# Two transformer blocks with latent, sparse and compressed attention, MoE, MLP

A Trainium2 kernel in raw Bass, and a series of changes to it. Each change is traced through the code, then its result is given.

The residual stream sits transposed in `xT`, eight tiles of 128 features by 512 tokens, and `plan` numbers every tensor-engine group of the two blocks in advance. Group g writes `bank[g % BANKS]` and adds one to `mm_done` on its last matmul; the engine that empties the bank adds one to `freed[g % BANKS]`, which `g_free` and `g_read` wait on (the closing `tp_out` groups raise `s_ct` instead). Weights stream by DMA through a ring of four slots, each with its own `loaded` semaphore. In each normalisation `act` squares the tiles, `pe` sums them with a matmul against `ones`, `act` takes the square root, and `dve` applies the reciprocal and the gain, counted by `s_sq`, `s_std` and `s_h`. The scalar stream also holds `tap` calls, each of which copies a buffer to DRAM and waits on `s_dbg` for that copy.

## The inputs

The reference program's inputs, by name, type and shape:

~~~text
x: float32 [1, 512, 1024]
c: float32 [1, 1024]
positions: int32 [1, 512]
w_ada: float32 [1, 1024, 6144]
b_ada: float32 [1, 6144]
g_mix: float32 [1, 1024]
w_in: float32 [1, 1024, 4000]
g_q: float32 [1, 256]
w_uq: float32 [1, 256, 768]
g_kv: float32 [1, 128]
w_uk: float32 [1, 128, 512]
w_uv: float32 [1, 128, 512]
rel_bias: float32 [1, 8, 513]
w_oa: float32 [1, 512, 1024]
w_ob: float32 [1, 512, 1024]
w_out: float32 [1, 1024, 1024]
g_ffn: float32 [1, 1024]
w_rg: float32 [1, 1024, 4]
b_rg: float32 [1, 4]
w_re: float32 [1, 1024, 32]
b_re: float32 [1, 32]
w_gate: float32 [1, 32, 1024, 256]
w_up: float32 [1, 32, 1024, 256]
w_down: float32 [1, 32, 256, 1024]
g_final: float32 [1024]
g_attn_2: float32 [2, 1024]
g_mlp_2: float32 [2, 1024]
w_up_2: float32 [2, 1024, 4096]
w_down_2: float32 [2, 4096, 1024]
rel_bias_2: float32 [32, 8]
a_w_in_2: float32 [1, 1024, 456]
a_g_q_lat_2: float32 [1, 256]
a_g_kv_lat_2: float32 [1, 128]
a_g_k_idx_2: float32 [1, 64]
a_w_uq_2: float32 [1, 256, 8, 128]
a_w_q_idx_2: float32 [1, 256, 8, 64]
a_w_uk_2: float32 [1, 128, 8, 128]
a_w_uv_2: float32 [1, 128, 8, 128]
a_w_o_2: float32 [1, 1024, 1024]
g_kv_shared_2: float32 [1024]
w_kv_shared_2: float32 [1024, 1536]
cmp_pos_k_2: float32 [32, 128]
cmp_pos_v_2: float32 [32, 128]
cmp_w1_k_2: float32 [4096, 256]
cmp_w2_k_2: float32 [256, 128]
cmp_w1_v_2: float32 [4096, 256]
cmp_w2_v_2: float32 [256, 128]
b_w_in_2: float32 [1, 1024, 1048]
b_w_o_2: float32 [1, 1024, 1024]
g_final_2: float32 [1024]
~~~

## The kernel

This version passes the check below. Parts that the changes do not touch are left out, as marked.

~~~python
from contextlib import ExitStack
import numpy as np
import concourse.bass as bass
from concourse import mybir
ALU = mybir.AluOpType
ACT = mybir.ActivationFunctionType
F32 = mybir.dt.float32
I32 = mybir.dt.int32
AXX = mybir.AxisListType.X
P = 128
T = 512
D = 1024
KD = D // P
NT = T // P
H = 8
NOPE, ROPE, QK, VD = 64, 32, 96, 64
QL, KVL = 256, 128
NE, FF = 32, 256
NG = 4
DFF = 4096
TOPK = 128
NCMP, CSTR, CLEN = 31, 16, 32
NEG = -1e30
TAKEN = -3e38
EPS = 1e-6
BANKS = 8
SLOTS = 4
SLOTW = 4352
TOEW = 640
TWO_PI = float(2 * np.pi)
# ... lines 31 to 33 left out
MAGIC = float(1.5 * 2 ** 23)
PI = 3.1415925
VROWS = {}
# ... lines 37 to 42 left out
VN = _at
ATTS = ("mla", "ca", "dsa", "slc", "win")
ITEMS = H * NT
def plan():
    G, at = {}, [0]
    W, chunks = {}, []
    def group(name, n=1):
        G[name] = at[0]
        at[0] += n
    def chunk(name, ndma=1):
        W[name] = len(chunks)
        chunks.append([ndma, at[0] - 1])
    def attention(a):
        G[a] = at[0]
        for s in range(ITEMS + 3):
            if s < ITEMS:
                group((a, "S", s))
            if 0 <= s - 2 < ITEMS:
                group((a, "T", s - 2))
            if 0 <= s - 3 < ITEMS:
                group((a, "V", s - 3))
    def ffn(name, n, up, down):
        G[name] = at[0]
        def au(e):
            at[0] += 4
            chunk((name, "U", e), up)
        def dn(e):
            at[0] += 8
            chunk((name, "D", e), down)
        au(0)
        for i in range(n // 2 - 1):
            au(2 * i + 1)
            dn(2 * i)
            au(2 * i + 2)
            dn(2 * i + 1)
        au(n - 1)
        dn(n - 2)
        dn(n - 1)
# ... lines 81 to 114 left out
        chunk(("o_w", c), 2)
    for c in range(2):
        group(("out", c), 4)
        chunk(("out_w", c))
    group("norm_ffn")
    group("router")
    chunk("router_w", 2)
    group("combT")
    ffn("moe", NE, 2, 1)
    group("norm_first")
    group("norm_attn0")
    group("dlat", 5)
    chunk("d_in", 2)
    group("norm_cq")
    group("norm_ckv")
    group("norm_kidx")
    group("dq", H)
    group("qidx", 4)
    chunk("d_uq", 2)
# ... lines 134 to 174 left out
    group("norm_mlp1")
    ffn("mlp1", 8, 1, 1)
    group("norm_final")
    group("tp_out", 2 * NT)
    value, count = [], [0] * SLOTS
    for n, (ndma, _) in enumerate(chunks):
        count[n % SLOTS] += 16 * ndma
        value.append(count[n % SLOTS])
    return G, W, [last for _, last in chunks], value
NORMS = (("mix", 8), ("q", 2), ("kv", 1), ("ffn", 8), ("first", 8), ("attn0", 8), ("cq", 2), ("ckv", 1), ("kidx", 1),
         ("mlp0", 8), ("kvs", 8), ("attn1", 8), ("mlp1", 8), ("final", 8))
def two_block_kernel(nc, a, out):
    G, W, W_LAST, W_VALUE = plan()
    NB = {}
    tiles_before = 0
    for k, (n, t) in enumerate(NORMS):
        NB[n] = (k, tiles_before, t)
        tiles_before += t
    with ExitStack() as ctx:
        def sb(name, shape, dt=F32):
            return ctx.enter_context(nc.sbuf_tensor(name, shape, dt))
        def sem(name):
            return ctx.enter_context(nc.semaphore(name))
# ... lines 198 to 213 left out
        vecT = sb("vecT", [P, P])
        silu_c = sb("silu_c", [P, KD])
        modT = sb("modT", [P, 48])
        scale1 = sb("scale1", [P, KD])
        scale2 = sb("scale2", [P, KD])
        rot = sb("rotate_half", [P, ROPE])
        inv_freq = sb("inv_freq", [P, 1])
        stat = sb("stat", [P, 3, 3])
        posT = sb("posT", [P, 2, CLEN])
        g_first = sb("g_first", [P, KD])
        small = sb("small", [P, 512])
        bank = [ctx.enter_context(nc.psum_tensor(f"bank{i}", [P, 512], F32)) for i in range(BANKS)]
        mm_done = sem("mm_done")
        freed = [sem(f"bank_freed{i}") for i in range(BANKS)]
        loaded = [sem(f"weights_loaded{i}") for i in range(SLOTS)]
        s_const = sem("constants_made")
        s_maskmade = sem("mask_steps")
        s_x = sem("x_loaded")
        s_vec = sem("vectors_loaded")
# ... lines 233 to 270 left out
        rv_dram = nc.dram_tensor("reversed_bias", (H, TOEW), F32, kind="Internal").ap()
        rv2_dram = nc.dram_tensor("reversed_bias2", (H, TOEW), F32, kind="Internal").ap()
        toe_dram = nc.dram_tensor("bias_by_place", (H, P, T), F32, kind="Internal").ap()
        toe2_dram = nc.dram_tensor("bias2_by_place", (H, P, T), F32, kind="Internal").ap()
        comb_dram = nc.dram_tensor("combine_rows", (NE, T), F32, kind="Internal").ap()
        def ar(off, *shape, rows=P):
            n = int(np.prod(shape))
            v = arena[0:rows, off:off + n]
# ... lines 279 to 292 left out
        r_off = [6144]
        def rsmall(*shape):
            v = ar(r_off[0], *shape)
            r_off[0] += int(np.prod(shape))
            return v
# ... lines 298 to 319 left out
        def col(name, j=0, n=1):
            return vecT[:, VROWS[name] + j:VROWS[name] + j + n]
        def ws(c, shape, off=0):
            n = shape[0] * shape[1]
            return ring[:, c % SLOTS, off:off + n].rearrange("p (a b) -> p a b", a=shape[0])
        def done(g, it=0):
            return g + 1 + 24 * it
        def psum(g):
            return bank[g % BANKS]
        table1, table1_T = ar(13824, 513, rows=H), ar(14340, 3 * H)
        def att_shape(s):
            return s // NT, s % NT, (s % NT + 1) * P
# ... lines 332 to 356 left out
        def att_rows(kind, h):
            return slice(64 * (h % 2), 64 * (h % 2) + 64) if kind in ("mla", "ca") else slice(0, P)
        def att_out(kind, h, qt):
            q = slice(qt * P, qt * P + P)
            if kind in ("mla", "ca"):
                return (o_a if kind == "mla" else o_b)[att_rows(kind, h), h // 2, q]
            return (o_lat if kind == "dsa" else o_n)[:, h, q]
        ATT_BASE = {k: n * ITEMS for n, k in enumerate(ATTS)}
        ATT_SCALE = {"mla": QK ** -0.5, "ca": 64 ** -0.5, "dsa": 1.0, "slc": 1.0, "win": 1.0}
        def g_free(eng, g, it=0):
            if g >= BANKS:
                eng.wait_ge(freed[g % BANKS], g // BANKS + 3 * it)
        def g_read(eng, g, it=0):
            eng.wait_ge(freed[g % BANKS], g // BANKS + 1 + 3 * it)
        def w_ready(eng, c, it=0):
            per = W_VALUE[c + SLOTS] - W_VALUE[c] if not isinstance(it, int) else 0
            eng.wait_ge(loaded[c % SLOTS], W_VALUE[c] + (per * it if per else 0))
# ... lines 374 to 389 left out
            def slot(c):
                if c >= SLOTS:
                    sp.wait_ge(mm_done, done(W_LAST[c - SLOTS]))
                return c
# ... lines 394 to 399 left out
            def kt(w, c0=0, n=None):
                n = w.shape[1] - c0 if n is None else n
                return w[:, c0:c0 + n].rearrange("(k p) n -> p k n", p=P)
# ... lines 403 to 448 left out
            def one(w, e):
                return w[e] if isinstance(e, int) else w[bass.ds(e, 1)].rearrange("a k n -> (a k) n")
            def moe_up(e, c):
                v = ws(c, (KD, 2 * FF))
                return [(v[:, :, 0:FF], one(a["w_gate"][0], e).rearrange("(k p) n -> p k n", p=P)),
                        (v[:, :, FF:2 * FF], one(a["w_up"][0], e).rearrange("(k p) n -> p k n", p=P))]
            def moe_down(e, c):
                return [(ws(c, (FF // P, D)), one(a["w_down"][0], e).rearrange("(k p) n -> p k n", p=P))]
# ... lines 457 to 471 left out
                def up(b, c):
                    cols = up_w[:, 512 * b:512 * b + 512] if isinstance(b, int) else up_w[:, bass.ds(b * 512, 512)]
                    return [(ws(c, (KD, 512)), cols.rearrange("(k p) n -> p k n", p=P))]
                def down(b, c):
                    rows = down_w[512 * b:512 * b + 512, :] if isinstance(b, int) else down_w[bass.ds(b * 512, 512), :]
                    return [(ws(c, (4, D)), rows.rearrange("(k p) n -> p k n", p=P))]
# ... lines 478 to 498 left out
            def link(ins):
                ins.then_inc(s_g, 1)
                chain[0] += 1
                pool.wait_ge(s_g, chain[0])
# ... lines 503 to 566 left out
        def _(pe):
            next_group = [0]
            def begin(g, it=0):
                g_free(pe, g, it)
                return psum(g)
            def tile(g, dst, pairs, it=0, fresh=True):
# ... lines 573 to 576 left out
                return last
            def norm(name, tiles, rows=P):
                k, base, nt = NB[name]
                g = G["norm_" + name]
                g_free(pe, g)
                for j in range(nt):
                    pe.wait_ge(s_sq, base + j + 1)
                    last = pe.matmul(psum(g)[:, :], ones[0:rows, :], tiles[j], start=(j == 0), stop=(j == nt - 1))
                last.then_inc(mm_done, 1)
            def h_ready(name):
                k, base, nt = NB[name]
                pe.wait_ge(s_h, base + nt)
            def attention(kind):
                base = ATT_BASE[kind]
                for s in range(ITEMS + 3):
                    if s < ITEMS:
                        h, qt, n = att_shape(s)
                        g = G[(kind, "S", s)]
                        g_free(pe, g)
                        pe.matmul(psum(g)[:, 0:n], att_q(kind, h, qt), att_k(kind, h, n), start=True, stop=True)\
                            .then_inc(mm_done, 1)
                    if 0 <= s - 2 < ITEMS:
                        i = s - 2
                        h, qt, n = att_shape(i)
                        g = G[(kind, "T", i)]
                        g_free(pe, g)
                        pe.wait_ge(s_norm, base + i + 1)
                        for kt in range(qt + 1):
                            last = pe.transpose(psum(g)[:, kt * P:kt * P + P],
                                                sbuf_p[:, (base + i) % 3, kt * P:kt * P + P], ident[:, :])
                        last.then_inc(mm_done, 1)
                    if 0 <= s - 3 < ITEMS:
                        i = s - 3
                        h, qt, n = att_shape(i)
                        g = G[(kind, "V", i)]
                        g_free(pe, g)
                        g_read(pe, G[(kind, "T", i)])
                        for kt in range(qt + 1):
                            last = pe.matmul(psum(g)[att_rows(kind, h), 0:P], att_v(kind, h, kt),
                                             sbuf_pt[:, (base + i) % 2, kt * P:kt * P + P],
                                             start=(kt == 0), stop=(kt == qt))
                        last.then_inc(mm_done, 1)
            def ffn(name, n, up_k, down_k, hidden, s_hidden):
                kper = down_k
                def au(e, par, g, c, it):
                    w_ready(pe, c, it)
                    w = ws(c, (KD, 512))
                    for m in range(4):
                        tile(g + m, psum(g + m)[:, :],
                             [(w[:, k, up_k[m]:up_k[m] + P], hT[:, k, :]) for k in range(KD)], it)\
                            .then_inc(mm_done, 1)
                def dn(e, par, g, c, it):
                    w_ready(pe, c, it)
                    w = ws(c, (kper, D))
                    pe.wait_ge(s_hidden, kper * e + kper)
                    for j in range(KD):
                        tile(g + j, psum(g + j)[:, :],
                             [(w[:, f, j * P:j * P + P], hidden[:, par, f, :]) for f in range(kper)], it)\
                            .then_inc(mm_done, 1)
                ffn_schedule(pe, name, n, au, dn)
# ... lines 637 to 642 left out
            pe.wait_ge(s_x, 16 * NT)
            for j in range(KD):
                g = G["tp_x"] + j
                for t in range(NT):
                    last = pe.transpose(psum(g)[:, t * P:t * P + P], x_tok[:, t, j * P:j * P + P], ident[:, :])
                last.then_inc(mm_done, 1)
            pe.wait_ge(s_vec, 16 * 14)
            g = G["vec"]
            pe.transpose(begin(g)[:, 0:VN], vec_in[0:VN, :], ident[0:VN, 0:VN]).then_inc(mm_done, 1)
            pe.wait_ge(s_misc, 16 * 9)
            g = G["pos"]
            begin(g)
            for n in range(2):
                last = pe.transpose(psum(g)[:, n * CLEN:n * CLEN + CLEN], small[0:CLEN, n * P:n * P + P],
                                    ident[0:CLEN, 0:CLEN])
            last = pe.transpose(psum(g)[:, 2 * CLEN:2 * CLEN + KD], small[0:KD, 384:512], ident[0:KD, 0:KD])
            last.then_inc(mm_done, 1)
            g = G["toe2"]
            table = small[0:32, 256:264]
            begin(g)
            pe.matmul(psum(g)[0:H, :], table, arena[0:32, 15000:15512], start=True, stop=True).then_inc(mm_done, 1)
            begin(g + 1)
            pe.matmul(psum(g + 1)[0:H, 0:128], table, arena[0:32, 15512:15640], start=True, stop=True)\
                .then_inc(mm_done, 1)
            g = G["table_T"]
# ... lines 668 to 773 left out
                            [(hT[:, k, t * P:t * P + P], w[:, k, :]) for k in range(KD)], fresh=False)
            last.then_inc(mm_done, 1)
            g = G["combT"]
            pe.wait_ge(s_rt, 1)
            begin(g)
            for t in range(NT):
                last = pe.transpose(psum(g)[0:NE, t * P:t * P + P], combine[:, t, :], ident[:, :])
            last.then_inc(mm_done, 1)
            ffn("moe", NE, (0, FF, P, FF + P), 2, e_hid, s_hid)
            norm("first", [hT[:, j, :] for j in range(KD)])
            norm("attn0", [hT[:, j, :] for j in range(KD)])
            h_ready("attn0")
            c = W["d_in"]
            w = ws(c, (KD, 520))
            w_ready(pe, c)
            g = G["dlat"]
            for m in range(4):
                tile(g + m, psum(g + m)[:, :], [(w[:, k, m * P:m * P + P], hT[:, k, :]) for k in range(KD)])\
                    .then_inc(mm_done, 1)
# ... lines 793 to 845 left out
            for h in range(H):
                g = G["o_up"] + h
                tile(g, psum(g)[:, :], [(w_v[:, h, :], o_lat[:, h, :])]).then_inc(mm_done, 1)
            for h in range(H):
                g_read(pe, G["o_up"] + h)
# ... lines 851 to 868 left out
            for n, name in enumerate("kv"):
# ... lines 870 to 872 left out
                for m in range(2):
                    g = G[("cmp1", name)] + m
                    tile(g, psum(g)[:, 0:62],
                         [(ws(W[("cmp1_w", name, j // 16)], (16, 256))[:, j % 16, m * P:m * P + P],
                           cmp_blk[:, n, j, :]) for j in range(CLEN)]).then_inc(mm_done, 1)
            c = W["cmp2_w"]
            w_ready(pe, c)
# ... lines 880 to 955 left out
        def _(act):
            def vec(name, ap, n):
                act.dma_start(vec_in[VROWS[name]:VROWS[name] + n, :], ap.rearrange("(a b) -> a b", b=P))\
                    .then_inc(s_vec, 16)
# ... lines 960 to 972 left out
            for n in range(2):
                act.dma_start(vec_in[r:r + 1, 64 * n:64 * n + 64], a["a_g_k_idx_2"][0:1, :]).then_inc(s_vec, 16)
            act.dma_start(small[0:CLEN, 0:P], a["cmp_pos_k_2"]).then_inc(s_misc, 16)
            act.dma_start(small[0:CLEN, P:2 * P], a["cmp_pos_v_2"]).then_inc(s_misc, 16)
            act.dma_start(small[0:32, 256:264], a["rel_bias_2"]).then_inc(s_misc, 16)
            act.dma_start(arena[0:32, 15000:15000 + TOEW], a["bucket_onehot"]).then_inc(s_misc, 16)
            act.dma_start(rot[64:96, :], a["rotate"]).then_inc(s_misc, 16)
            act.dma_start(inv_freq[64:96, :], a["inv_freq"]).then_inc(s_misc, 16)
            act.dma_start(sbuf_s[64:96, 0, :].bitcast(I32), bass.AP(a["positions"].tensor, 0, [[0, ROPE], [1, T]]))\
                .then_inc(s_misc, 16)
            act.dma_start(small[0:KD, 384:512], a["g_final"].rearrange("(a b) -> a b", b=P)).then_inc(s_misc, 16)
            act.dma_start(table1, a["rel_bias"][0]).then_inc(s_misc, 16)
            act.dma_start(rbias[:, 0:4], bass.AP(a["b_rg"].tensor, 0, [[0, P], [1, 4]])).then_inc(s_ropein, 16)
            act.dma_start(rbias[:, 4:36], bass.AP(a["b_re"].tensor, 0, [[0, P], [1, 32]])).then_inc(s_ropein, 16)
            def evac(g, dst, src=None, scale=1.0, it=0, func=ACT.Copy):
                act.wait_ge(mm_done, done(g, it))
                act.activation(dst, psum(g)[:, :] if src is None else src, func, scale=scale)\
                    .then_inc(freed[g % BANKS], 1)
            def norm(name, src, sq, dst_free=True):
                for s, q in zip(src, sq):
                    act.activation(q, s, ACT.Square).then_inc(s_sq, 1)
                g = G["norm_" + name]
                g_read(act, g)
                act.activation(rtmp[:, :], rtmp[:, :], ACT.Sqrt).then_inc(s_std, 1)
            def full_norm(name):
                act.wait_ge(mm_done, G["norm_" + name])
                norm(name, [xT[:, j, :] for j in range(KD)], [hT[:, j, :] for j in range(KD)])
            s_dbg = sem("dbg")
            dn_ = [0]
            def tap(name, ap):
                t = nc.dram_tensor("dbg_" + name, [int(v) for v in ap.shape], F32, kind="Internal").ap()
                act.dma_start(t, ap).then_inc(s_dbg, 16)
                dn_[0] += 16
                act.wait_ge(s_dbg, dn_[0])
            def attention(kind, pt_free=None):
                base = ATT_BASE[kind]
                for s in range(ITEMS + 3):
                    if s < ITEMS:
                        i = base + s
                        h, qt, n = att_shape(s)
                        act.wait_ge(s_score, i + 1)
                        if s >= 3:
                            act.wait_ge(mm_done, done(G[(kind, "T", s - 3)]))
                        act.activation(sbuf_p[:, i % 3, 0:n], sbuf_s[:, i % 2, 0:n], ACT.Exp,
                                       bias=stat[:, i % 3, 0:1], accum_out=stat[:, i % 3, 1:2]).then_inc(s_exp, 1)
                    if 0 <= s - 2 < ITEMS:
                        j = s - 2
                        h, qt, n = att_shape(j)
                        if j >= 2:
                            act.wait_ge(mm_done, done(G[(kind, "V", j - 2)]))
                        g = G[(kind, "T", j)]
                        evac(g, sbuf_pt[:, (base + j) % 2, 0:n], psum(g)[:, 0:n])
                    if 0 <= s - 3 < ITEMS and kind not in ("slc", "win"):
                        j = s - 3
                        h, qt, n = att_shape(j)
                        g = G[(kind, "V", j)]
                        evac(g, att_out(kind, h, qt), psum(g)[att_rows(kind, h), 0:P])
# ... lines 1030 to 1033 left out
            g = G["toe2"]
            act.wait_ge(mm_done, done(g + 1))
            rv2 = sbuf_p[0:H, 0:2, :].rearrange("p a b -> p (a b)")
            evac(g, rv2[:, 0:512], psum(g)[0:H, :])
# ... lines 1038 to 1064 left out
            norm("q", [lat_raw[:, j, :] for j in range(2)], [lat_sq[:, j, :] for j in range(2)])
            act.wait_ge(s_h, NB["q"][1] + 2)
            norm("kv", [lat_raw[:, 2, :]], [lat_sq[:, 2, :]])
            for h in range(H):
# ... lines 1069 to 1078 left out
            attention("ca")
            for c in range(2):
                if c == 1:
                    act.wait_ge(s_mrg, 4)
                for n, dst in (("a", sig_a), ("b", sig_b)):
                    for m in range(4):
                        evac(G[("gate" + n, c)] + m, dst[:, m, :], func=ACT.Sigmoid)
            for m in range(8):
                g_read(act, G[("out", m // 4)] + m % 4)
            tap("oa", o_a[:, :, :]); tap("ob", o_b[:, :, :]); tap("x1", xT[:, :, :])
            full_norm("ffn")
            act.wait_ge(s_rt_sub, 1)
            act.activation(r_all[:, :, :], r_all[:, :, :], ACT.Exp).then_inc(s_a, 1)
            act.wait_ge(s_rt_sub, 2)
            act.activation(r_sel[:, :, :], r_sel[:, :, :], ACT.Exp).then_inc(s_a, 1)
            g = G["combT"]
            evac(g, combT[:, :], psum(g)[0:NE, :])
            g_read(act, g)
            act.dma_start(comb_dram, combT[:, :]).then_inc(s_cst, 16)
            def moe_au(e, par, g, c, it):
                for f in range(2):
                    act.wait_ge(mm_done, done(g + 2 * f, it))
                    if not (isinstance(e, int) and e < 2):
                        act.wait_ge(s_hid, 2 * e - 2)
                    act.activation(e_silu[:, par, f, :], psum(g + 2 * f)[:, :], ACT.Silu)\
                        .then_inc(freed[(g + 2 * f) % BANKS], 1)
            def nothing(e, par, g, c, it):
                pass
            g0 = G["moe"]
            moe_au(0, 0, g0, 0, 0)
            moe_au(1, 1, g0 + 4, 0, 0)
            moe_au(2, 0, g0 + 16, 0, 0)
            with act.Fori(1, NE // 2 - 1) as i:
                moe_au(2 * i + 1, 1, g0 + 4, 0, i)
                moe_au(2 * i + 2, 0, g0 + 16, 0, i)
            moe_au(NE - 1, 1, g0 + 4 + 24 * (NE // 2 - 1), 0, 0)
            for j in range(KD):
                g_read(act, G["norm_first"] - KD + j)
            full_norm("first")
            act.wait_ge(s_h, NB["first"][1] + KD)
            tap("x2", xT[:, :, :])
            full_norm("attn0")
            g = G["dlat"]
            for m in range(4):
                evac(g + m, d_raw[:, m, :])
            for m in range(4):
                g_read(act, g + m)
            norm("cq", [d_raw[:, j, :] for j in range(2)], [d_sq[:, j, :] for j in range(2)])
            act.wait_ge(s_h, NB["cq"][1] + 2)
            norm("ckv", [d_raw[:, 2, :]], [d_sq[:, 2, :]])
            act.wait_ge(s_h, NB["ckv"][1] + 1)
            norm("kidx", [d_raw[0:64, 3, :]], [d_sq[0:64, 3, :]])
            act.wait_ge(s_h, NB["kidx"][1] + 1)
            for h in range(H):
                evac(G["dq"] + h, dq[:, h, :])
# ... lines 1134 to 1142 left out
                if n >= 2:
                    act.wait_ge(s_iacc, n - 1)
                k = (n // H + 2) * P
                evac(g, sbuf_s[:, n % 2, 0:k], psum(g)[:, 0:k], func=ACT.Relu)
            attention("dsa")
            for h in range(H):
                evac(G["o_up"] + h, o_dsa[:, h, :])
            for m in range(8):
                g_read(act, G[("d_o", m // 4)] + m % 4)
            tap("x3", xT[:, :, :]); tap("olat", o_lat[:,:,:]); tap("sel", sel_neg[:,:,:])
            full_norm("mlp0")
            for j in range(KD):
                g_read(act, G["norm_kvs"] - KD + j)
            tap("x4", xT[:, :, :])
            full_norm("kvs")
            for m in range(4):
                evac(G[("kvs", 0)] + m, cmp_raw[:, m, :])
            for n, kd, vd in ((1, k_slc, v_slc), (2, k_win, v_win)):
                for m in range(2):
                    evac(G[("kvs", n)] + m, kd[:, m, :])
                for t in range(NT):
                    g = G[("kvs", n)] + 2 + t
                    evac(g, vd[:, t, :], psum(g)[:, 0:256])
# ... lines 1166 to 1176 left out
            g = G["ngate"]
            act.wait_ge(mm_done, done(g))
            act.activation(n_gate[:, :, :], psum(g)[:, 0:96].rearrange("p (a b) -> p a b", a=NT), ACT.Sigmoid)\
                .then_inc(freed[g % BANKS], 1)
            for qt in range(NT):
                act.wait_ge(s_csub, qt + 1)
                act.activation(c_sc[:, :, :], c_sc[:, :, :], ACT.Exp).then_inc(s_cexp, 1)
                for half in range(2):
                    g = G[("cT", qt)] + half
                    if qt >= 1:
                        act.wait_ge(mm_done, done(G[("cV", qt - 1)] + half))
                    evac(g, c_pT[0:NCMP, 4 * half:4 * half + 4, :].rearrange("p a b -> p (a b)"),
                         psum(g)[0:NCMP, :])
                for half in range(2):
                    g = G[("cV", qt)] + half
                    evac(g, o_n[:, 4 * half:4 * half + 4, qt * P:qt * P + P],
                         psum(g)[:, :].rearrange("p (a b) -> p a b", a=4))
            attention("slc")
            attention("win")
            for m in range(8):
                g_read(act, G[("n_o", m // 4)] + m % 4)
            tap("x5", xT[:, :, :]); tap("kc", kcT[:,:,:]); tap("vc", vc[0:31,:,:])
            full_norm("mlp1")
            for j in range(KD):
                g_read(act, G["norm_final"] - KD + j)
            full_norm("final")
        @block.vector
        def _(dve):
            chain = [0]
            def link(ins):
                ins.then_inc(s_v, 1)
                chain[0] += 1
                dve.wait_ge(s_v, chain[0])
            def evac(g, dst, src=None, it=0):
                dve.wait_ge(mm_done, done(g, it))
                dve.tensor_copy(dst, psum(g)[:, :] if src is None else src).then_inc(freed[g % BANKS], 1)
            def norm(name, src, dst, gain, shift=None, n=D):
                k, base, nt = NB[name]
                g = G["norm_" + name]
                dve.wait_ge(mm_done, done(g))
                dve.tensor_scalar(rtmp[:, :], psum(g)[:, :], 1.0 / n, EPS, ALU.mult, ALU.add)\
                    .then_inc(freed[g % BANKS], 1)
                dve.wait_ge(s_std, k + 1)
                link(dve.reciprocal(rstd[:, :], rtmp[:, :]))
                for j in range(nt):
                    ins = dve.scalar_tensor_tensor(out=dst[j], in0=src[j], scalar=gain(j), in1=rstd[:, :],
                                                   op0=ALU.mult, op1=ALU.mult)
                    if shift is None:
                        ins.then_inc(s_h, 1)
                if shift is None:
                    dve.wait_ge(s_h, base + nt)
                else:
                    link(ins)
                    for j in range(nt):
                        dve.tensor_scalar(dst[j], dst[j], shift(j), None, ALU.add).then_inc(s_h, 1)
            def full_norm(name, gain, shift=None):
                norm(name, [xT[:, j, :] for j in range(KD)], [hT[:, j, :] for j in range(KD)], gain, shift)
            def attention(kind):
                base, scale = ATT_BASE[kind], ATT_SCALE[kind]
                for s in range(ITEMS + 3):
                    if s < ITEMS:
                        i = base + s
                        h, qt, n = att_shape(s)
                        g = G[(kind, "S", s)]
                        dve.wait_ge(mm_done, done(g))
                        if i >= 2:
                            dve.wait_ge(s_exp, i - 1)
                        bias = (chunk_mask if kind == "mla" else toe[:, h, :])[:, T - n:T]
                        if kind == "dsa" and qt:
                            m = h * 3 + qt - 1
                            dve.wait_ge(s_bm, m + 1)
                            bias = bms[m % 2][:, 0:n]
                        dve.scalar_tensor_tensor(out=sbuf_s[:, i % 2, 0:n], in0=psum(g)[:, 0:n], scalar=scale,
                                                 in1=bias, op0=ALU.mult, op1=ALU.add)\
                            .then_inc(freed[g % BANKS], 1)
                        g_read(dve, g)
                        dve.tensor_reduce(stat[:, i % 3, 0:1], sbuf_s[:, i % 2, 0:n], AXX, ALU.max, negate=True)\
                            .then_inc(s_score, 1)
                    if 0 <= s - 1 < ITEMS:
                        j = s - 1
                        i = base + j
                        h, qt, n = att_shape(j)
                        dve.wait_ge(s_exp, i + 1)
                        dve.reciprocal(stat[:, i % 3, 2:3], stat[:, i % 3, 1:2]).then_inc(s_rcp, 1)
                        dve.wait_ge(s_rcp, i + 1)
                        if kind in ("slc", "win"):
                            gate = n_gate[:, qt, 3 * h + (1 if kind == "slc" else 2):
                                          3 * h + (2 if kind == "slc" else 3)]
                            dve.tensor_scalar(sbuf_p[:, i % 3, 0:n], sbuf_p[:, i % 3, 0:n], stat[:, i % 3, 2:3],
                                              gate, ALU.mult, ALU.mult).then_inc(s_norm, 1)
                        else:
                            dve.tensor_scalar(sbuf_p[:, i % 3, 0:n], sbuf_p[:, i % 3, 0:n], stat[:, i % 3, 2:3],
                                              None, ALU.mult).then_inc(s_norm, 1)
                    if 0 <= s - 3 < ITEMS and kind in ("slc", "win"):
                        j = s - 3
                        h, qt, n = att_shape(j)
                        g = G[(kind, "V", j)]
                        dve.wait_ge(mm_done, done(g))
                        o = att_out(kind, h, qt)
                        dve.tensor_tensor(o, psum(g)[:, 0:P], o, ALU.add).then_inc(freed[g % BANKS], 1)
            def add_to_x(g, j, it=0, gate=None):
                dve.wait_ge(mm_done, done(g, it))
                if gate is None:
                    ins = dve.tensor_tensor(xT[:, j, :], psum(g)[:, :], xT[:, j, :], ALU.add)
                else:
                    ins = dve.scalar_tensor_tensor(out=xT[:, j, :], in0=psum(g)[:, :], scalar=gate,
                                                   in1=xT[:, j, :], op0=ALU.mult, op1=ALU.add)
                ins.then_inc(freed[g % BANKS], 1)
            for j in range(0, KD, 2):
                evac(G["tp_x"] + j, xT[:, j, :])
            g = G["vec"]
            evac(g, vecT[:, 0:VN], psum(g)[:, 0:VN])
            g = G["pos"]
            dve.wait_ge(mm_done, done(g))
            link(dve.tensor_copy(posT[:, :, :], psum(g)[:, 0:2 * CLEN].rearrange("p (a b) -> p a b", a=2)))
            dve.tensor_copy(g_first[:, :], psum(g)[:, 2 * CLEN:2 * CLEN + KD]).then_inc(freed[g % BANKS], 1)
            dve.wait_ge(s_misc, 16 * 9)
            r = slice(64, 96)
            ang, k_, red = sbuf_p[r, 2, :], rstd[r, :], sbuf_pt[r, 0, :]
            link(dve.tensor_copy(ang, sbuf_s[r, 0, :].bitcast(I32)))
            link(dve.tensor_scalar(ang, ang, inv_freq[r, 0:1], None, ALU.mult))
            link(dve.tensor_scalar(k_, ang, float(1 / TWO_PI), MAGIC, ALU.mult, ALU.add))
            link(dve.tensor_scalar(k_, k_, MAGIC, None, ALU.subtract))
            for cc in (C1, C2, C3):
                link(dve.scalar_tensor_tensor(out=ang, in0=k_, scalar=-cc, in1=ang, op0=ALU.mult, op1=ALU.add))
            link(dve.tensor_scalar(red, ang, -PI, PI, ALU.max, ALU.min))
# ... lines 1303 to 1308 left out
            for c in range(12):
                g = G[("mod", c)]
                dve.wait_ge(mm_done, done(g))
                dve.tensor_tensor(modT[:, 4 * c:4 * c + 4], psum(g)[:, 0:4], col("b_ada", 4 * c, 4), ALU.add)\
                    .then_inc(freed[g % BANKS], 1)
                g_read(dve, g)
            for dst, k, gn in ((scale1, 1, "g_mix"), (scale2, 4, "g_ffn")):
# ... lines 1316 to 1322 left out
            def rotate(g, src, dst):
                dve.wait_ge(mm_done, done(g))
                dve.tensor_tensor(sbuf_p[r, 0, :], psum(g)[r, :], sin_t, ALU.mult).then_inc(freed[g % BANKS], 1)
                link(dve.tensor_tensor(sbuf_p[r, 1, :], src, cos_t, ALU.mult))
                g_read(dve, g)
                x0, x1 = sbuf_p[r, 0, :], sbuf_p[r, 1, :]
                if len(dst.shape) == 3:
                    x0, x1 = (v.unsqueeze(1).broadcast_to([ROPE, H, T]) for v in (x0, x1))
                dve.tensor_tensor(dst, x0, x1, ALU.add).then_inc(s_rotd, 1)
            dve.wait_ge(s_rv2, 16)
            rotate(G["krot"], kr_raw[r, :], k_mla[r, :, :])
# ... lines 1334 to 1340 left out
            for c in range(2):
# ... lines 1342 to 1344 left out
                for j in range(4):
                    jj = 4 * c + j
                    g = G[("oa", jj)]
                    dve.wait_ge(mm_done, done(g))
                    dve.tensor_tensor(sbuf_p[:, 0, :], psum(g)[:, :], sig_a[:, j, :], ALU.mult)\
                        .then_inc(freed[g % BANKS], 1)
                    g2 = G[("ob", jj)]
                    dve.wait_ge(mm_done, done(g2))
                    dve.tensor_tensor(sbuf_p[:, 1, :], psum(g2)[:, :], sig_b[:, j, :], ALU.mult)\
                        .then_inc(freed[g2 % BANKS], 1)
                    g_read(dve, g)
                    g_read(dve, g2)
# ... lines 1357 to 1364 left out
            g = G["router"]
            dve.wait_ge(mm_done, done(g))
            dve.wait_ge(s_ropein, 32)
            lg = psum(g)[:, 0:144].rearrange("p (t n) -> p t n", t=NT)
            dve.tensor_tensor(r_all[:, :, 0:36], lg, rbias[:, :].unsqueeze(1).broadcast_to([P, NT, 36]), ALU.add)\
                .then_inc(freed[g % BANKS], 1)
            g_read(dve, g)
            def bc(v, n):
                return v.unsqueeze(2).broadcast_to([P, NT, n])
# ... lines 1374 to 1421 left out
            def moe_au(e, par, g, c, it):
                half = e // 2 if isinstance(e, int) else None
                turn = half if half is not None else (it if par else it + 1)
                for f in range(2):
                    gu = g + 2 * f + 1
                    dve.wait_ge(mm_done, done(gu, it))
                    g_read(dve, g + 2 * f, it)
                    dve.tensor_tensor(e_silu[:, par, f, :], psum(gu)[:, :], e_silu[:, par, f, :], ALU.mult)\
                        .then_inc(freed[gu % BANKS], 1)
                    if f == 0:
                        dve.wait_ge(s_cld[par], 16 + 16 * turn)
                    g_read(dve, gu, it)
                    dve.tensor_tensor(e_hid[:, par, f, :], e_silu[:, par, f, :], e_comb[:, par, :], ALU.mult)\
                        .then_inc(s_hid, 1)
            def moe_dn(e, par, g, c, it):
                for j in range(KD):
                    add_to_x(g + j, j, it, gate=modT[:, 40 + j:41 + j])
            ffn_schedule(dve, "moe", NE, moe_au, moe_dn)
            def mlp(name, n, s_hidden):
                def au(e, par, g, c, it):
                    for f in range(4):
                        dve.wait_ge(mm_done, done(g + f, it))
                        dve.tensor_scalar(m_hid[:, par, f, :], psum(g + f)[:, :], 0.0, None, ALU.max)\
                            .then_inc(freed[(g + f) % BANKS], 1)
                        g_read(dve, g + f, it)
                        dve.tensor_tensor(m_hid[:, par, f, :], m_hid[:, par, f, :], m_hid[:, par, f, :], ALU.mult)\
                            .then_inc(s_hidden, 1)
                def dn(e, par, g, c, it):
                    for j in range(KD):
                        add_to_x(g + j, j, it)
                ffn_schedule(dve, name, n, au, dn)
            def x_settled(g):
                for j in range(KD):
                    g_read(dve, g - KD + j)
            x_settled(G["norm_first"])
            norm("first", [xT[:, j, :] for j in range(KD)], [xT[:, j, :] for j in range(KD)],
                 lambda j: g_first[:, j:j + 1])
            full_norm("attn0", lambda j: col("g_attn_2", j))
            g = G["dlat"] + 4
            dve.wait_ge(mm_done, done(g))
            dve.tensor_scalar(widx[:, :, :], psum(g)[:, 0:NT * H].rearrange("p (t h) -> p t h", t=NT),
                              float(H ** -0.5 * 64 ** -0.5), None, ALU.mult).then_inc(freed[g % BANKS], 1)
            norm("cq", [d_raw[:, j, :] for j in range(2)], [cq_n[:, j, :] for j in range(2)],
                 lambda j: col("a_g_q_lat_2", j), n=QL)
            norm("ckv", [d_raw[:, 2, :]], [ckv_n[:, 0, :]], lambda j: col("a_g_kv_lat_2"), n=KVL)
            norm("kidx", [d_raw[:, 3, :]], [kidx_n[:, 0, :]], lambda j: col("a_g_k_idx_2"), n=64)
# ... lines 1468 to 1508 left out
            for qt in range(NT):
                g = G[("cS", qt)]
                dve.wait_ge(mm_done, done(g))
                m0, m1 = (c_mask[:, k, qt * NCMP:qt * NCMP + NCMP].unsqueeze(1).broadcast_to([P, H, NCMP])
                          for k in range(2))
                if qt:
                    dve.wait_ge(mm_done, done(G[("cT", qt - 1)] + 1))
                dve.tensor_tensor(c_sc[:, :, :], psum(g)[:, 0:H * NCMP].rearrange("p (h n) -> p h n", h=H), m0,
                                  ALU.add).then_inc(freed[g % BANKS], 1)
                g_read(dve, g)
                link(dve.tensor_reduce(c_st[:, 0, :], c_sc[:, :, :], AXX, ALU.max))
# ... lines 1520 to 1536 left out
            full_norm("mlp1", lambda j: col("g_mlp_2", 8 + j))
            mlp("mlp1", 8, s_hidm[1])
            x_settled(G["norm_final"])
            full_norm("final", lambda j: col("g_final", j))
            for n in range(2 * NT):
                g = G["tp_out"] + n
                dve.wait_ge(mm_done, done(g))
                dve.tensor_copy(xT[:, n, :], psum(g)[:, :]).then_inc(s_ct, 1)
_INS = ("x c positions w_ada b_ada g_mix w_in g_q w_uq g_kv w_uk w_uv rel_bias w_oa w_ob w_out g_ffn w_rg b_rg w_re "
        "b_re w_gate w_up w_down g_final g_attn_2 g_mlp_2 w_up_2 w_down_2 rel_bias_2 a_w_in_2 a_g_q_lat_2 "
        "a_g_kv_lat_2 a_g_k_idx_2 a_w_uq_2 a_w_q_idx_2 a_w_uk_2 a_w_uv_2 a_w_o_2 g_kv_shared_2 w_kv_shared_2 "
        "cmp_pos_k_2 cmp_pos_v_2 cmp_w1_k_2 cmp_w2_k_2 cmp_w1_v_2 cmp_w2_v_2 b_w_in_2 b_w_o_2 g_final_2").split()
def shape_constants():
    half = ROPE // 2
    inv = np.float32(10000.0) ** (-np.arange(half, dtype=np.float32) / np.float32(half))
    rotate = np.zeros((ROPE, ROPE), np.float32)
    for i in range(half):
        rotate[i + half, i] = -1.0
        rotate[i, i + half] = 1.0
    dist = np.maximum(511 - np.arange(TOEW), 0)
    large = 16 + sum((dist.astype(np.int64) ** 2 >= 256 * 2 ** k).astype(np.int64) for k in range(1, 16))
    bucket = np.where(dist < 16, dist, np.minimum(large, 31))
    onehot = (bucket[None, :] == np.arange(32)[:, None]).astype(np.float32)
    return {"inv_freq": np.tile(inv.astype(np.float32), 2)[:, None], "rotate": rotate, "bucket_onehot": onehot}
def kernel(**inputs):
# ... lines 1562 to 1567 left out
    for name, arr in given.items():
        arrays[f"in_{name}"] = arr
        aps[name] = nc.dram_tensor(f"in_{name}", arr.shape, mybir.dt.from_np(arr.dtype), kind="ExternalInput").ap()
    out = nc.dram_tensor("out_y", (1, T, D), F32, kind="ExternalOutput").ap()
# ... lines 1572 to 1575 left out
~~~

## The check

Each version is built for the chip and then run in the instruction-level simulator with its race detector on. The run must end, and the outputs must be finite and agree with the reference within bounds. A version can fail by a data race (a PSUM bank conflict among them), a semaphore race, a deadlock, NaN or inf, wrong values, a read of memory that it has not written, or a refusal by the build. The simulator fills memory that was never written with NaN and refuses most reads of bytes that still belong to an earlier tile.

## Change 1, to the kernel above

~~~diff
--- before.py
+++ after.py
@@ -997,13 +997,6 @@
             def full_norm(name):
                 act.wait_ge(mm_done, G["norm_" + name])
                 norm(name, [xT[:, j, :] for j in range(KD)], [hT[:, j, :] for j in range(KD)])
-            s_dbg = sem("dbg")
-            dn_ = [0]
-            def tap(name, ap):
-                t = nc.dram_tensor("dbg_" + name, [int(v) for v in ap.shape], F32, kind="Internal").ap()
-                act.dma_start(t, ap).then_inc(s_dbg, 16)
-                dn_[0] += 16
-                act.wait_ge(s_dbg, dn_[0])
             def attention(kind, pt_free=None):
                 base = ATT_BASE[kind]
                 for s in range(ITEMS + 3):
@@ -1085,7 +1078,6 @@
                         evac(G[("gate" + n, c)] + m, dst[:, m, :], func=ACT.Sigmoid)
             for m in range(8):
                 g_read(act, G[("out", m // 4)] + m % 4)
-            tap("oa", o_a[:, :, :]); tap("ob", o_b[:, :, :]); tap("x1", xT[:, :, :])
             full_norm("ffn")
             act.wait_ge(s_rt_sub, 1)
             act.activation(r_all[:, :, :], r_all[:, :, :], ACT.Exp).then_inc(s_a, 1)
@@ -1116,7 +1108,6 @@
                 g_read(act, G["norm_first"] - KD + j)
             full_norm("first")
             act.wait_ge(s_h, NB["first"][1] + KD)
-            tap("x2", xT[:, :, :])
             full_norm("attn0")
             g = G["dlat"]
             for m in range(4):
@@ -1149,11 +1140,9 @@
                 evac(G["o_up"] + h, o_dsa[:, h, :])
             for m in range(8):
                 g_read(act, G[("d_o", m // 4)] + m % 4)
-            tap("x3", xT[:, :, :]); tap("olat", o_lat[:,:,:]); tap("sel", sel_neg[:,:,:])
             full_norm("mlp0")
             for j in range(KD):
                 g_read(act, G["norm_kvs"] - KD + j)
-            tap("x4", xT[:, :, :])
             full_norm("kvs")
             for m in range(4):
                 evac(G[("kvs", 0)] + m, cmp_raw[:, m, :])
@@ -1195,7 +1184,6 @@
             attention("win")
             for m in range(8):
                 g_read(act, G[("n_o", m // 4)] + m % 4)
-            tap("x5", xT[:, :, :]); tap("kc", kcT[:,:,:]); tap("vc", vc[0:31,:,:])
             full_norm("mlp1")
             for j in range(KD):
                 g_read(act, G["norm_final"] - KD + j)
~~~

The change deletes the debug helper `tap`, its semaphore `s_dbg` and counter `dn_`, and every `tap` call that copied buffers to DRAM from the scalar engine's stream. Two things are to be checked: whether the remaining waits alone order each `full_norm` Square on `act` after the `dve` writes of `xT` and the last reads of `hT`, and whether no remaining line uses `tap`, `s_dbg` or `dn_`.

`full_norm` on `act` opens with `act.wait_ge(mm_done, G["norm_" + name])`. Each group adds one to `mm_done` on its last matmul, and the Trainium skill (page "TensorE: Matmul & The Clock Gate") states that matmuls complete in program order. The count is therefore reached when every lower-numbered group has finished reading `hT`.

For `xT`, `add_to_x` puts its increment of `freed[g % BANKS]` on the instruction that writes the tile, and each `g_read` loop asks for `g // BANKS + 1` on eight groups. Before `attn0` the wait on `s_h` is for 19 + 8 = 27, the last eight coming from the in-place writes of `first`. `s_dbg` was raised only by DMAs that `act` issued after these waits, so waiting on it carried no event of `dve` or `pe`. Of the kernel's own buffers those DMAs only read; what they write are the `dbg_` tensors that `tap` makes.

The diff deletes the definitions together with five lines holding eleven `tap` calls. The names are local to the `act` body, and no remaining printed line uses them, so nothing waits for a lost increment.

Verdict: it passes the check.

Result: the version passed the check.

## Change 2, to the kernel above

~~~diff
--- before.py
+++ after.py
@@ -121,7 +121,6 @@
     chunk("router_w", 2)
     group("combT")
     ffn("moe", NE, 2, 1)
-    group("norm_first")
     group("norm_attn0")
     group("dlat", 5)
     chunk("d_in", 2)
@@ -181,7 +180,7 @@
         count[n % SLOTS] += 16 * ndma
         value.append(count[n % SLOTS])
     return G, W, [last for _, last in chunks], value
-NORMS = (("mix", 8), ("q", 2), ("kv", 1), ("ffn", 8), ("first", 8), ("attn0", 8), ("cq", 2), ("ckv", 1), ("kidx", 1),
+NORMS = (("mix", 8), ("q", 2), ("kv", 1), ("ffn", 8), ("attn0", 8), ("cq", 2), ("ckv", 1), ("kidx", 1),
          ("mlp0", 8), ("kvs", 8), ("attn1", 8), ("mlp1", 8), ("final", 8))
 def two_block_kernel(nc, a, out):
     G, W, W_LAST, W_VALUE = plan()
@@ -220,7 +219,6 @@
         inv_freq = sb("inv_freq", [P, 1])
         stat = sb("stat", [P, 3, 3])
         posT = sb("posT", [P, 2, CLEN])
-        g_first = sb("g_first", [P, KD])
         small = sb("small", [P, 512])
         bank = [ctx.enter_context(nc.psum_tensor(f"bank{i}", [P, 512], F32)) for i in range(BANKS)]
         mm_done = sem("mm_done")
@@ -649,13 +647,12 @@
             pe.wait_ge(s_vec, 16 * 14)
             g = G["vec"]
             pe.transpose(begin(g)[:, 0:VN], vec_in[0:VN, :], ident[0:VN, 0:VN]).then_inc(mm_done, 1)
-            pe.wait_ge(s_misc, 16 * 9)
+            pe.wait_ge(s_misc, 16 * 8)
             g = G["pos"]
             begin(g)
             for n in range(2):
                 last = pe.transpose(psum(g)[:, n * CLEN:n * CLEN + CLEN], small[0:CLEN, n * P:n * P + P],
                                     ident[0:CLEN, 0:CLEN])
-            last = pe.transpose(psum(g)[:, 2 * CLEN:2 * CLEN + KD], small[0:KD, 384:512], ident[0:KD, 0:KD])
             last.then_inc(mm_done, 1)
             g = G["toe2"]
             table = small[0:32, 256:264]
@@ -780,7 +777,6 @@
                 last = pe.transpose(psum(g)[0:NE, t * P:t * P + P], combine[:, t, :], ident[:, :])
             last.then_inc(mm_done, 1)
             ffn("moe", NE, (0, FF, P, FF + P), 2, e_hid, s_hid)
-            norm("first", [hT[:, j, :] for j in range(KD)])
             norm("attn0", [hT[:, j, :] for j in range(KD)])
             h_ready("attn0")
             c = W["d_in"]
@@ -980,7 +976,6 @@
             act.dma_start(inv_freq[64:96, :], a["inv_freq"]).then_inc(s_misc, 16)
             act.dma_start(sbuf_s[64:96, 0, :].bitcast(I32), bass.AP(a["positions"].tensor, 0, [[0, ROPE], [1, T]]))\
                 .then_inc(s_misc, 16)
-            act.dma_start(small[0:KD, 384:512], a["g_final"].rearrange("(a b) -> a b", b=P)).then_inc(s_misc, 16)
             act.dma_start(table1, a["rel_bias"][0]).then_inc(s_misc, 16)
             act.dma_start(rbias[:, 0:4], bass.AP(a["b_rg"].tensor, 0, [[0, P], [1, 4]])).then_inc(s_ropein, 16)
             act.dma_start(rbias[:, 4:36], bass.AP(a["b_re"].tensor, 0, [[0, P], [1, 32]])).then_inc(s_ropein, 16)
@@ -1113,9 +1108,7 @@
                 moe_au(2 * i + 2, 0, g0 + 16, 0, i)
             moe_au(NE - 1, 1, g0 + 4 + 24 * (NE // 2 - 1), 0, 0)
             for j in range(KD):
-                g_read(act, G["norm_first"] - KD + j)
-            full_norm("first")
-            act.wait_ge(s_h, NB["first"][1] + KD)
+                g_read(act, G["norm_attn0"] - KD + j)
             tap("x2", xT[:, :, :])
             full_norm("attn0")
             g = G["dlat"]
@@ -1287,10 +1280,8 @@
             g = G["vec"]
             evac(g, vecT[:, 0:VN], psum(g)[:, 0:VN])
             g = G["pos"]
-            dve.wait_ge(mm_done, done(g))
-            link(dve.tensor_copy(posT[:, :, :], psum(g)[:, 0:2 * CLEN].rearrange("p (a b) -> p a b", a=2)))
-            dve.tensor_copy(g_first[:, :], psum(g)[:, 2 * CLEN:2 * CLEN + KD]).then_inc(freed[g % BANKS], 1)
-            dve.wait_ge(s_misc, 16 * 9)
+            evac(g, posT[:, :, :], psum(g)[:, 0:2 * CLEN].rearrange("p (a b) -> p a b", a=2))
+            dve.wait_ge(s_misc, 16 * 8)
             r = slice(64, 96)
             ang, k_, red = sbuf_p[r, 2, :], rstd[r, :], sbuf_pt[r, 0, :]
             link(dve.tensor_copy(ang, sbuf_s[r, 0, :].bitcast(I32)))
@@ -1453,9 +1444,7 @@
             def x_settled(g):
                 for j in range(KD):
                     g_read(dve, g - KD + j)
-            x_settled(G["norm_first"])
-            norm("first", [xT[:, j, :] for j in range(KD)], [xT[:, j, :] for j in range(KD)],
-                 lambda j: g_first[:, j:j + 1])
+            x_settled(G["norm_attn0"])
             full_norm("attn0", lambda j: col("g_attn_2", j))
             g = G["dlat"] + 4
             dve.wait_ge(mm_done, done(g))
@@ -1543,7 +1532,7 @@
                 dve.wait_ge(mm_done, done(g))
                 dve.tensor_copy(xT[:, n, :], psum(g)[:, :]).then_inc(s_ct, 1)
 _INS = ("x c positions w_ada b_ada g_mix w_in g_q w_uq g_kv w_uk w_uv rel_bias w_oa w_ob w_out g_ffn w_rg b_rg w_re "
-        "b_re w_gate w_up w_down g_final g_attn_2 g_mlp_2 w_up_2 w_down_2 rel_bias_2 a_w_in_2 a_g_q_lat_2 "
+        "b_re w_gate w_up w_down g_attn_2 g_mlp_2 w_up_2 w_down_2 rel_bias_2 a_w_in_2 a_g_q_lat_2 "
         "a_g_kv_lat_2 a_g_k_idx_2 a_w_uq_2 a_w_q_idx_2 a_w_uk_2 a_w_uv_2 a_w_o_2 g_kv_shared_2 w_kv_shared_2 "
         "cmp_pos_k_2 cmp_pos_v_2 cmp_w1_k_2 cmp_w2_k_2 cmp_w1_v_2 cmp_w2_v_2 b_w_in_2 b_w_o_2 g_final_2").split()
 def shape_constants():
~~~

The change removes the `first` normalisation of `xT` between the two blocks, with its group, `NORMS` entry, `g_first` buffer and `g_final` input. Two things are to be checked: whether `xT`, without the scaling by `rstd` and `g_first`, is the residual stream that the reference carries into the second block, and whether every wait on `s_misc` and every group or norm index agrees with the reduced counts.

`norm("first", ...)` on `dve` has the `xT` tiles as both source and destination: each token's 1024 features are multiplied by `g_first[:, j:j + 1]` and by `rstd`, the reciprocal root of their mean square plus 1e-6. The accepted kernel carries that stream onward, with `g_final` and `g_final_2` as separate inputs. After the change `full_norm("attn0", ...)` comes next, and its result goes to `hT`, so `xT` keeps its raw magnitude and the input `g_final` enters nowhere.

Later branches are computed from normalised `hT` and do not grow with `xT`, and `add_to_x(g + j, j, it)` adds them without a factor. The ratio of stream to branch changes per token and per feature. The `final` norm removes one common scale per token, so it cannot restore that ratio or the missing gain.

On `s_misc` eight DMAs remain, and both waits ask for 16 * 8 = 128. The group and the `NORMS` entry vanish on all engines together, so the indices and the `s_sq`, `s_std` and `s_h` offsets agree. The program runs through and delivers wrong values.

Verdict: it gives wrong values.

Result: the version gave wrong values.

~~~text
output 0 (1, 512, 1024): relative error 7.058e-01 (under 2e-2 is asked for); farthest at (0, 381, 218): 30.096364974975586 for -106.17577362060547
~~~

## Change 3, to the kernel above

~~~diff
--- before.py
+++ after.py
@@ -649,13 +649,12 @@
             pe.wait_ge(s_vec, 16 * 14)
             g = G["vec"]
             pe.transpose(begin(g)[:, 0:VN], vec_in[0:VN, :], ident[0:VN, 0:VN]).then_inc(mm_done, 1)
-            pe.wait_ge(s_misc, 16 * 9)
+            pe.wait_ge(s_misc, 16 * 8)
             g = G["pos"]
             begin(g)
             for n in range(2):
                 last = pe.transpose(psum(g)[:, n * CLEN:n * CLEN + CLEN], small[0:CLEN, n * P:n * P + P],
                                     ident[0:CLEN, 0:CLEN])
-            last = pe.transpose(psum(g)[:, 2 * CLEN:2 * CLEN + KD], small[0:KD, 384:512], ident[0:KD, 0:KD])
             last.then_inc(mm_done, 1)
             g = G["toe2"]
             table = small[0:32, 256:264]
~~~

The change removes the tensor-engine transpose of `small[0:KD, 384:512]` into the `pos` bank and lowers that engine's `s_misc` wait from 16 * 9 to 16 * 8. Two things are to be checked: whether the `pos` bank columns that `dve` copies into `g_first` hold the transposed `g_final`, and whether the lowered `s_misc` threshold guarantees that every DMA feeding the following transposes and matmuls has landed.

`dve` still copies `psum(g)[:, 2 * CLEN:2 * CLEN + KD]`, columns 64 to 71 of the `pos` bank, into `g_first`. The transposes left in the group write columns 0 to 31 and 32 to 63. Nothing in it writes 64 to 71, so `g_first` no longer receives `g_final`. That is a fault of values, and it comes into play only behind the wait in front of the group.

`act` still issues nine DMAs on `s_misc`, the one into `small[0:KD, 384:512]` included, for a total of 9 * 16 = 144. `pe` now waits for 128. The first eight reach 128, and so do the last eight with the first, `cmp_pos_k_2`, still outstanding. The Trainium skill (page "DMA: Bandwidth & Descriptors") states that completion is not FIFO per issuing engine.

`pe` reads `small[0:CLEN, n * P:n * P + P]`, the table in `small[0:32, 256:264]` and the one-hot rows in `arena` behind this wait. Any of these may not have landed when it passes: a semaphore race, harmful on a chip too.

Verdict: it fails with a semaphore race.

Result: the version failed with a semaphore race.

~~~text
SemaphoreRace: PE (I-573) waits for semaphore $117 small_inputs_loaded >= 128, which can be met by Activation (I-5526) (incremented it to 16), Activation (I-5527) (incremented it to 32), Activation (I-5528) (incremented it to 48), Activation (I-5529) (incremented it to 64), Activation (I-5530) (incremented it to 80), Activation (I-5531) (incremented it to 96), Activation (I-5532) (incremented it to 112), Activation (I-5533) (incremented it to 128) and also by Activation (I-5527) (incremented it to 32), Activation (I-5528) (incremented it to 48), Activation (I-5529) (incremented it to 64), Activation (I-5530) (incremented it to 80), Activation (I-5531) (incremented it to 96), Activation (I-5532) (incremented it to 112), Activation (I-5533) (incremented it to 128), Activation (I-5534) (incremented it to 144): on hardware the wait may pass after either.
~~~
